# A change to a kernel

A Trainium2 kernel in raw Bass. Each change is traced through the code before it is run; then its result is given, and at the end why.

## The inputs

From the reference program:

~~~python
D_MODEL = 1024
BATCH = 1
SEQ = 256
DEPTH = 2
GRID_W = 64
CTX_LEN = 256
M_HEADS = 4
M_DQK = 128
M_DV = 256
M_CHUNK = 64
M_QK = M_HEADS * M_DQK
M_V = M_HEADS * M_DV
M_GATES = 2 * 2 * M_HEADS
A_HEADS = 8
A_KV_HEADS = 2
A_GROUP = A_HEADS // A_KV_HEADS
A_HD = 128
A_Q = A_HEADS * A_HD
A_KV = A_KV_HEADS * A_HD
Q_BLOCK = 128
ROPE_THETA = 10000.0
C_WIDTH = D_MODEL
CONV_K = 3
D_FF = 4 * D_MODEL
N_MOD = 6
EPS = 1e-6
COL_SIZES = (M_QK, M_QK, M_V, M_V, M_GATES, A_Q, A_KV, A_KV, C_WIDTH, C_WIDTH, C_WIDTH, D_MODEL, D_MODEL, D_MODEL)
IN_COLS = sum(COL_SIZES)
kernel_name = 'hybrid_mlstm_gqa_shortconv_prefix_block'
_drawn_inputs = setup_inputs
def setup_inputs(seed: int = 0) -> dict:
    key = jax.random.key(seed)
    ks = jax.random.split(key, 24)
    nrm = jax.random.normal
    f32 = jnp.float32
    ib = 0.1 * nrm(ks[8], (DEPTH, 2, 1, M_HEADS), f32)
    fb = 3.0 + jnp.linspace(0.0, 3.0, M_HEADS, dtype=f32)[None, None, None, :] + 0.1 * nrm(ks[9], (DEPTH, 2, 1, M_HEADS), f32)
    return {
        'x': nrm(ks[0], (BATCH, SEQ, D_MODEL), f32),
        'c': nrm(ks[1], (BATCH, D_MODEL), f32),
        'ctx': nrm(ks[2], (BATCH, CTX_LEN, D_MODEL), f32),
        'c_ctx': nrm(ks[3], (D_MODEL,), f32),
        'w_ada': nrm(ks[4], (DEPTH, D_MODEL, N_MOD * D_MODEL), f32) * (0.5 * D_MODEL ** -0.5),
        'b_ada': 0.02 * nrm(ks[5], (DEPTH, N_MOD * D_MODEL), f32),
        'norm1': 1.0 + 0.05 * nrm(ks[6], (DEPTH, D_MODEL), f32),
        'norm2': 1.0 + 0.05 * nrm(ks[7], (DEPTH, D_MODEL), f32),
        'w_in': nrm(ks[10], (DEPTH, D_MODEL, IN_COLS), f32) * D_MODEL ** -0.5,
        'mlstm_gate_b': jnp.concatenate([ib, fb], axis=2),
        'mlstm_norm': 1.0 + 0.05 * nrm(ks[11], (DEPTH, M_V), f32),
        'q_norm': 1.0 + 0.05 * nrm(ks[12], (DEPTH, A_HD), f32),
        'k_norm': 1.0 + 0.05 * nrm(ks[13], (DEPTH, A_HD), f32),
        'conv_w': nrm(ks[14], (DEPTH, CONV_K, C_WIDTH), f32) * CONV_K ** -0.5,
        'w_proj_m': nrm(ks[15], (DEPTH, M_V, D_MODEL), f32) * M_V ** -0.5,
        'w_proj_a': nrm(ks[16], (DEPTH, A_Q, D_MODEL), f32) * A_Q ** -0.5,
        'w_proj_c': nrm(ks[17], (DEPTH, C_WIDTH, D_MODEL), f32) * C_WIDTH ** -0.5,
        'w_out': nrm(ks[18], (DEPTH, D_MODEL, D_MODEL), f32) * D_MODEL ** -0.5,
        'w_up': nrm(ks[19], (DEPTH, D_MODEL, D_FF), f32) * D_MODEL ** -0.5,
        'w_down': nrm(ks[20], (DEPTH, D_FF, D_MODEL), f32) * D_FF ** -0.5,
        'final_norm': 1.0 + 0.05 * nrm(ks[21], (D_MODEL,), f32),
    }
def setup_inputs(seed=0):
    import zlib
    import numpy as np
    out = dict(_drawn_inputs(seed))
    spreads = {}
    factors = {'mlstm_norm': 8.0, 'q_norm': 8.0, 'k_norm': 8.0}
    for name, (base, spread) in spreads.items():
        noise = np.random.default_rng([zlib.crc32(name.encode()), seed]).standard_normal(out[name].shape)
        drawn = base * np.exp(spread * noise) if base else spread * noise
        out[name] = __import__('jax').numpy.asarray(drawn.astype(out[name].dtype))
    for name, factor in factors.items():
        out[name] = (out[name] * factor).astype(out[name].dtype)
    return out
~~~

## The kernel

This version passes the check below. Parts that the changes do not touch are left out, as marked.

~~~python
from contextlib import ExitStack
import numpy as np
import concourse.bass as bass
from concourse import mybir
F32 = mybir.dt.float32
F32R = mybir.dt.float32r
ALU = mybir.AluOpType
ACT = mybir.ActivationFunctionType
AX = mybir.AxisListType.X
P = 128
D = 1024
KT = D // P
DEPTH = 2
CTX = 256
LAT = 256
TOK = CTX + LAT
TT = TOK // P
GRID_W = 64
MH, MQK, MV = 4, 128, 256
AH, AKV, AHD = 8, 2, 128
CONV_K = 3
FF = 4 * D
PC = 256
NB = PC // P
NC = D // PC
EPS = 1e-6
ROPE_THETA = 10000.0
RAW = 3
# ... lines 29 to 34 left out
ROW_ADA, ROW_N1, ROW_N2, ROW_MN, ROW_CONV, ROW_QN, ROW_KN = 0, 48, 56, 64, 72, 96, 97
ROWS = 98
BACK = [1, 0, 3, 2]
def make_constants():
    ident = np.eye(P, dtype=np.float32)
    rot = np.zeros((P, P), np.float32)
# ... lines 41 to 50 left out
    ang = (pos[d // 64][:, :] * inv[d % 32][:, None]).astype(np.float32)
    sel = np.zeros((P, 4, 8), np.float32)
    for g in range(2):
# ... lines 54 to 61 stand in the diff
    elif s < CTX // P:
        out = [(0, P * (s + 1)), (CTX, TOK)]
# ... lines 64 to 71 left out
    at, res = 0, []
# ... lines 73 to 80 left out
def make_plan():
    plan = []
    def panel(kind, l, c, b=0):
        plan.append(dict(k="panel", kind=kind, l=l, c=c, b=b))
    def step(k, l, **kw):
# ... lines 86 to 117 stand in the diff
                step("qrot", l, j=j - 3)
            if 2 <= j <= 6:
                step("qbc", l, j=j - 2)
            if 1 <= j <= 5:
                step("qss", l, j=j - 1)
        seq = [("gate", c // 2, 0) if c % 2 == 0 else ("proj", c // 2, 0) for c in range(2, 8)]
# ... lines 124 to 139 stand in the diff
                step("probs", l, h=i - 1)
            if i < AH:
# ... lines 142 to 144 left out
        for c in range(NC):
            if c:
                panel("gate", l, c, 1)
            panel("proj", l, c, 1)
        for c in range(NC):
# ... lines 150 to 157 stand in the diff
                for j in range(NC - 1):
                    step("msplit", l, j=j)
            panel("proj", l, c, 2)
# ... lines 161 to 177 stand in the diff
    for st in plan:
# ... lines 179 to 187 stand in the diff
        uses[bank] += 1
    start = dict(k="start", l=0, u={})
    for name in range(3):
        use(start, f"par{name}", name)
    for kt in range(KT):
# ... lines 193 to 205 stand in the diff
            use(st, "f", 3)
        elif k == "gate_cols":
# ... lines 208 to 214 left out
        elif k == "value":
            for tt in range(TT) if st["l"] < DEPTH - 1 else range(CTX // P, TT):
                for d in range(2):
                    use(st, (tt, d), (2 * tt + d) % 4)
# ... lines 219 to 224 stand in the diff
            use(st, 0, 0)
# ... lines 226 to 228 left out
        elif k in ("scores", "probs"):
# ... lines 230 to 237 left out
PLAN, NPANELS, NSPLIT = make_plan()
PANELS = [st for st in PLAN if st["k"] == "panel"]
def panel_no(kind, l, c, b=0):
    return next(st["p"] for st in PANELS if (st["kind"], st["l"], st["c"], st["b"]) == (kind, l, c, b))
def trunk(nc, x, c, ctx_in, c_ctx, w_ada, b_ada, norm1, norm2, w_in, gate_b, mnorm, qnorm, knorm, conv_w,
          w_pm, w_pa, w_pc, w_out, w_up, w_down, fnorm, consts, out):
    ctx = ExitStack()
    with ctx:
        place = {}
        base = (nc.sbuf_base + 63) // 64 * 64
        def at(name, shape, dt, offset):
            return nc.alloc_sbuf_tensor_at(name, shape, dt, offset=base + offset)
        K16 = KT * TOK * 4
        o = 0
        xT = at("xT", [P, KT, TOK], F32, o); o += K16
        hH = at("hH", [P, KT, TOK], F32R, o); o += K16
        hL = at("hL", [P, KT, TOK], F32R, o); o += K16
        raw = at("raw", [P, RAW, KT, PC], F32, o); o += RAW * KT * PC * 4
        wH = at("wH", [P, 2, KT, PC], F32R, o); o += 2 * KT * PC * 4
        wL = at("wL", [P, 2, KT, PC], F32R, o); o += 2 * KT * PC * 4
        Y = o
# ... lines 259 to 261 left out
        rows = {n: at(n, [16, TOK], F32, Y + i * TOK * 4) for i, n in enumerate(names)}
# ... lines 263 to 272 left out
        T = o
        vaug = at("vaug", [P, TT, MH, MV + 1], F32, T)
        EP = at("EP", [P, 2, EPW], F32, T + 16448)
# ... lines 276 to 313 stand in the diff
        gain = at("gain", [P, KT, 2], F32, o); o += 64
        amax = at("amax", [P, 4], F32, o); o += 32
# ... lines 316 to 324 stand in the diff
            return ctx.enter_context(nc.semaphore(name))
# ... lines 326 to 328 left out
        s_raw = [sem(f"raw_loaded{i}") for i in range(RAW)]
        s_out = sem("out_stored")
        wH_ready = sem("weights_high_ready")
        wL_ready = sem("weights_rest_ready")
        panel_done = sem("panel_done")
        slot_free = [sem(f"slot_free{i}") for i in range(2)]
        full = [sem(f"bank_full{i}") for i in range(4)]
        free = [sem(f"bank_free{i}") for i in range(4)]
        s_const = sem("constants_ready")
        s_silu = sem("silu_ready")
        s_cexp = sem("c_exp_ready")
        s_xt = sem("x_turned")
        s_par = sem("params_ready")
# ... lines 342 to 347 stand in the diff
        ot_ready = sem("h_turned_scaled")
        wLv_ready = sem("weights_rest_vector_ready")
        sq_ready = sem("squares_ready")
        sq_used = sem("squares_used")
        hf_ready = sem("h_float_ready")
        hH_ready = sem("h_high_ready")
        h_ready = sem("h_ready")
# ... lines 355 to 357 left out
        wgH_ready = sem("gate_w_high_ready")
        wg_ready = sem("gate_w_ready")
        g_ready = sem("gates_tok_ready")
# ... lines 361 to 386 left out
        gate_exp = sem("gate_exp_ready")
# ... lines 388 to 397 left out
        def cols(l):
            return slice(0, TOK) if l < DEPTH - 1 else slice(CTX, TOK)
# ... lines 400 to 418 left out
        y_no, h_no = {}, {}
        n_y = n_h_ = n_x = 0
        x_no = {}
        for st in PLAN:
# ... lines 423 to 435 left out
            elif k == "panel" and st["kind"] in ("wo", "down"):
                x_no[l, st["kind"], st["b"], st["c"]] = n_x; n_x += 1
# ... lines 438 to 449 stand in the diff
                br = "mac"[b]
# ... lines 451 to 455 left out
            n = 2 if kind == "up" else 1
# ... lines 457 to 463 stand in the diff
            b, n = u
            eng.wait_ge(full[b], n + 1)
            return pc[:, b, :]
        n_fin = KT * 2 * DEPTH
# ... lines 468 to 476 stand in the diff
            sp.dma_start(con[:, :], consts).then_inc(s_small, 16)
# ... lines 478 to 489 left out
            for st in PLAN:
# ... lines 491 to 502 left out
                if st["k"] != "panel":
# ... lines 504 to 515 stand in the diff
                sp.wait_ge(f_ready, tt + 1)
                sp.dma_start(ov[:, tt, :], f_out[:, tt, :]).then_inc(s_out, 16)
            sp.wait_ge(s_out, 32)
        @block.tensor
        def _(pe):
            def claim(u):
                b, n = u
                if n:
                    pe.wait_ge(free[b], n)
                return pc[:, b, :]
            def filled(ins, u):
                ins.then_inc(full[u[0]], 1)
            def run_panel(st):
                p, kind, l = st["p"], st["kind"], st["l"]
# ... lines 530 to 548 stand in the diff
                    for tt in range(TT):
                        dst = pp[:, slot, tt // 2, (tt % 2) * PC:(tt % 2 + 1) * PC]
# ... lines 551 to 571 left out
            for st in PLAN:
# ... lines 573 to 575 left out
                elif k == "start":
# ... lines 577 to 582 left out
                    for kt in range(KT):
                        b = claim(u[f"x{kt}"])
# ... lines 585 to 627 stand in the diff
                    for name, g in (("i", 0), ("f", 1)):
# ... lines 629 to 759 left out
                elif k == "final":
                    for i in range(4):
                        b = claim(u[i])
                        pe.wait_ge(hf_ready, n_fin + 4 * (i % 2) + 4)
                        tt, half = i // 2, i % 2
# ... lines 765 to 769 left out
        def _(act):
            def split(st):
# ... lines 772 to 790 stand in the diff
                        split(nx)
                    kind, p, c_, b_ = st["kind"], st["p"], st["c"], st["b"]
                    slot = p % 2
# ... lines 794 to 844 left out
                    elif kind == "up":
                        act.wait_ge(panel_done, p + 1)
                        no = y_no[l, "up", b_, c_]
                        act.wait_ge(y_ready, no)
                        act.activation(y_tmp[:, :, ts_], src, ACT.Relu).then_inc(up_ready, 1)
# ... lines 850 to 874 stand in the diff
                    t0 = 0 if j == 0 else cols(l).start // P
                    act.activation(q_sd.rearrange("p (b t) -> p b t", b=NB)[:, :, t0:TT],
                                   b[:, 0:NB * TT].rearrange("p (b t) -> p b t", b=NB)[:, :, t0:TT],
                                   ACT.Sqrt, bias=eps).then_inc(qsd_ready, 1)
                elif k == "apply":
                    ts_ = slice(0, TOK) if not (l == DEPTH - 1 and st["n"] == 2) else cols(l)
                    if st["n"] == 2:
                        act.wait_ge(panel_done, panel_no("wo", l, NC - 1) + 1)
                    elif l:
                        act.wait_ge(panel_done, panel_no("up", l - 1, NC - 1, 3) + 1)
                    for kt in range(KT):
# ... lines 886 to 900 stand in the diff
                    h = st["h"]
# ... lines 902 to 905 left out
                    for d in range(2):
                        b = bank(act, u[f"m{d}"])
                        for s, row in enumerate(packed(l, d)):
                            for a, e, off in row:
                                last = act.activation(EP[:, d, off:off + e - a], b[:, a:e], ACT.Exp, scale=-1.0,
                                                      bias=g_col[:, d, s, d * MH + h:d * MH + h + 1])
# ... lines 912 to 961 left out
                elif k == "msplit":
                    j = st["j"]
                    act.wait_ge(m_ready, (l * 3 + 2) * NC + j + 1)
                    act.wait_ge(panel_done, panel_no("gate", l, NC - 1, 2) + 1)
                    act.activation(hH[:, 2 * j:2 * j + 2, cols(l)], merged[:, 2 * j:2 * j + 2, cols(l)],
# ... lines 967 to 972 stand in the diff
            def split(st):
                p, s = st["p"], st["s"]
                pool.wait_ge(wH_ready, s + 1)
                pool.tensor_tensor(wL[:, s % 2, 0:KP, :], raw[:, p % RAW, 0:KP, :], wH[:, s % 2, 0:KP, :].bitcast(F32),
                                   ALU.subtract).then_inc(wL_ready, 1)
# ... lines 978 to 988 stand in the diff
                    kind, c_, b_ = st["kind"], st["c"], st["b"]
# ... lines 990 to 998 left out
                    elif kind == "cc" and c_ == 0:
# ... lines 1000 to 1002 left out
                        pool.memset(c_u[:, :, :, LAT + 1:LAT + 2], 0.0).then_inc(cpad, 1)
                    elif kind == "cb":
                        y_rest(y_no[l, "c", c_], y_tmp[:, :, ts_], slice(2 * c_, 2 * c_ + 2), ts_)
                    elif kind == "up":
# ... lines 1007 to 1019 stand in the diff
                        pool.memset(rows["ones"][0:8, :], 1.0).then_inc(orow, 1)
                elif k == "weigh":
                    h = st["h"]
                    pool.wait_ge(P_ready, l * MH + h + 1)
# ... lines 1024 to 1045 left out
        def _(dve):
            count = [0]
            def link(ins):
                count[0] += 1
                ins.then_inc(dchain, 1)
                dve.wait_ge(dchain, count[0])
            def start_link(ins):
                count[0] += 1
                ins.then_inc(dchain, 1)
            def freed(ins, u):
                ins.then_inc(free[u[0]], 1)
            def split(st):
                p, s = st["p"], st["s"]
                dve.wait_ge(wH_ready, s + 1)
                dve.tensor_tensor(wL[:, s % 2, KP:KT, :], raw[:, p % RAW, KP:KT, :], wH[:, s % 2, KP:KT, :].bitcast(F32),
                                  ALU.subtract).then_inc(wLv_ready, 1)
            n_norm = 0
            for st in PLAN:
                k, l, u = st["k"], st["l"], st["u"]
                if k == "start":
# ... lines 1066 to 1076 left out
                    dve.tensor_copy(c2[:, :, 1], pars[2][:, 8:16]).then_inc(s_par, 1)
                    dve.wait_ge(s_par, 2)
                    dve.sem_inc(s_par, 1)
                    dve.wait_ge(s_cexp, 1)
# ... lines 1081 to 1086 stand in the diff
                    for kt in range(KT - 4, KT):
                        dve.wait_ge(free[u[f"x{kt}"][0]], u[f"x{kt}"][1] + 1)
                    dve.sem_inc(s_xt, KT)
                elif k == "panel":
# ... lines 1091 to 1094 left out
                    slot = p % 2
                    ts_ = cols(l)
# ... lines 1097 to 1111 stand in the diff
                        done = mv_ready if kind == "mv" else av_ready
                        dve.tensor_copy(dst, pp[:, slot, :, :].rearrange("p b (t n) -> p (b t) n", t=2)).then_inc(done, 1)
                        dve.wait_ge(done, MH * l + c_ + 1 if kind == "mv" else l + 1)
                        dve.sem_inc(slot_free[slot], 1)
                    elif kind == "proj":
                        dve.wait_ge(panel_done, p + 1)
                        dst = merged[:, 2 * c_:2 * c_ + 2, ts_] if b_ == 0 else gs[:, :, ts_]
# ... lines 1119 to 1165 left out
                    elif kind in ("wo", "down"):
# ... lines 1167 to 1176 left out
                                    start_link(i)
                        i.then_inc(x_ready, 1)
# ... lines 1179 to 1192 stand in the diff
                    ts_ = slice(0, TOK) if full_ else cols(l)
# ... lines 1194 to 1199 left out
                    for kt in range(KT):
                        link(dve.tensor_tensor(n_t[:, kt % 2, ts_], xT[:, kt, ts_], n_r[:, ts_], ALU.mult))
                        if kt >= 4:
                            dve.wait_ge(h_ready, h_no[l, n] + kt - 3)
                        for hs, v in hv:
                            i = dve.tensor_scalar(n_h[:, kt % 4, hs], n_t[:, kt % 2, hs], gain[:, kt, v:v + 1],
                                                  modT[:, l, sh + kt, v:v + 1], ALU.mult, ALU.add)
# ... lines 1207 to 1219 stand in the diff
                    dve.sem_inc(free[u["g"][0]], 1)
                    dve.tensor_copy(rows["g_back"][:, 0:CTX], rows["g_rows"][:, CTX - 1::-1]).then_inc(gr_ready, 1)
                    dve.tensor_copy(rows["g_back"][:, CTX:TOK], rows["g_rows"][:, TOK - 1:CTX - 1:-1]).then_inc(gr_ready, 1)
                elif k == "gate_sel":
                    R = {n: t[0:8, :] for n, t in rows.items()}
                    dve.wait_ge(s_wg, 80 * (l + 1))
                    b = bank(dve, u["f"])
                    freed(dve.tensor_scalar(R["f_pre"], b[0:8, :], gb[0:8, 1:2], None, ALU.add), u["f"])
# ... lines 1228 to 1233 stand in the diff
                    dve.wait_ge(orow, l + 1)
                    link(dve.tensor_tensor_scan(R["F_run"], R["ones"], R["log_f"], 0.0, ALU.mult, ALU.add))
# ... lines 1236 to 1243 left out
                    for nm, fr in (("M_back", "M_run"), ("a_back", "a_run")):
# ... lines 1245 to 1247 left out
                            start_link(i)
# ... lines 1249 to 1254 stand in the diff
                elif k == "gate_cols":
# ... lines 1256 to 1375 left out
                elif k == "probs":
# ... lines 1377 to 1383 left out
                    dve.sem_inc(pT_ready, 1)
                elif k == "final":
                    ts_ = cols(DEPTH)
                    for kt in range(KT):
# ... lines 1388 to 1395 stand in the diff
                        if i % 2 == 0:
                            start_link(j)
                            dve.wait_ge(dchain, count[0])
# ... lines 1399 to 1412 left out
def kernel(**inputs):
# ... lines 1414 to 1419 left out
    for name in _INS:
        a = _np.ascontiguousarray(inputs[name])
        arrays[f"in_{name}"] = a
        args.append(nc.dram_tensor(f"in_{name}", a.shape, _mybir.dt.from_np(a.dtype), kind="ExternalInput").ap())
    arrays["constants"] = make_constants()
    args.append(nc.dram_tensor("constants", (P, CONST_COLS), F32, kind="ExternalInput").ap())
    args.append(nc.dram_tensor("out", (1, LAT, D), F32, kind="ExternalOutput").ap())
    trunk(nc, *args)
    return _run(nc, [arrays], core_ids=[0]).results[0]["out"]
~~~

## The check

Each version is built for the chip and then run in the instruction-level simulator with its race detector on. The run must end, and the outputs must be finite and agree with the reference within bounds. A version can fail by a data race, a semaphore race, a deadlock, NaN or inf, wrong values, a read of memory that it has not written, or a refusal by the build. The simulator fills memory that was never written with NaN and refuses most reads of bytes that still belong to an earlier tile. The race detector takes semaphore waits and drains, with what follows from them, as order. Queue order serves between TensorE's matmuls and transposes, except in the row-tile case below; on another engine it does not order a compute instruction's write after an earlier compute instruction's read, whatever the distance. It also counts as data races, when nothing orders them, two engines on one PSUM bank and 32-partition quadrant, reads included; two matmuls from different row tiles of one tiling mode into one bank and quadrant; and two Pool instructions in which different Q7 cores both read or both write the same 16 partitions, the cores being counted from each operand's start partition. A wait on an engine's compute instruction covers its earlier compute instructions. Most reads of SBUF or PSUM bytes last written under another tensor's name are refused, padding included.

## Change 1, to the kernel above

~~~diff
--- before.py
+++ after.py
@@ -54,8 +54,10 @@
         for dr in range(2):
             for h in range(MH):
                 sel[dr * 8 + g * 4 + h, g * 2 + dr, dr * 4 + h] = 1.0
-    return np.concatenate([ident, rot, np.cos(ang), np.sin(ang), sel.reshape(P, 32)], axis=1).astype(np.float32)
-CONST_COLS = P + P + LAT + LAT + 32
+    add = np.zeros((P, 2), np.float32)
+    add[[0, 2], 0] = add[[1, 3], 1] = 1.0
+    return np.concatenate([ident, rot, np.cos(ang), np.sin(ang), sel.reshape(P, 32), add], axis=1).astype(np.float32)
+CONST_COLS = P + P + LAT + LAT + 32 + 2
 def spans(l, d, s):
     if d == 0:
         out = [(P * s, TOK)]
@@ -86,32 +88,52 @@
         plan.append(dict(k=k, l=l, **kw))
     def ada(l, a, b):
         for c in range(a, b):
+            if c % NC == 0:
+                settle()
             panel("ada", l, c)
-    ada(0, 0, 8)
+            if c % NC == NC - 1:
+                owed.append((l, c // NC))
+    def settle():
+        while owed:
+            l, m = owed.pop(0)
+            step("adaturn", l, m=m)
+    owed = []
     for l in range(DEPTH):
         more = l < DEPTH - 1
-        step("ss", l, n=1)
-        if l:
-            ada(l, 4, 8)
-        step("spread", l, n=1)
+        if l == 0:
+            for j in range(NC):
+                step("squares", l, n=1, j=j)
+            ada(0, 0, 8)
+        else:
+            ada(l, 3, 8)
+        settle()
         step("apply", l, n=1)
         step("gate_tok", l)
         panel("mk", l, 0)
-        step("gate_rows", l)
+        step("gate_sel", l)
         panel("mk", l, 1)
-        step("gate_sel", l)
+        step("gate_exp", l)
         panel("mq", l, 0)
+        step("gate_scan", l)
         panel("mq", l, 1)
+        step("gate_e", l)
+        panel("mv", l, 0)
+        step("gate_e2", l)
+        panel("mv", l, 1)
         step("gate_cols", l)
-        for h in range(MH):
-            panel("mv", l, h)
+        panel("mv", l, 2)
+        panel("mv", l, 3)
         for h in range(MH):
             step("weigh", l, h=h)
             panel("mo", l, h)
             ada(l, 8 + h, 9 + h)
+            if h:
+                step("turn", l, h=h - 1)
             step("value", l, h=h)
-            step("turn", l, h=h)
-        stream = [("ak", 0), ("aq", 0), ("aq", 1), ("aq", 2), ("aq", 3), ("av", 0), ("gate", 0), ("proj", 0)]
+        panel("av", l, 0)
+        settle()
+        step("turn", l, h=MH - 1)
+        stream = [("ak", 0), ("aq", 0), ("aq", 1), ("aq", 2), ("aq", 3), ("gate", 0), ("proj", 0)]
         for j, (kind, c) in enumerate(stream):
             panel(kind, l, c)
             if j >= 3:
@@ -124,16 +146,20 @@
         for i in range(AH + 2):
             if i < 6:
                 panel(seq[i][0], l, seq[i][1], 0)
-                ada(l, 12 + i, 13 + i)
+                settle()
+                if i == 0:
+                    step("qrot", l, j=4)
+                if i % 2:
+                    ada(l, 12 + i // 2, 13 + i // 2)
             elif i == 6:
-                ada(l, 18, 19)
                 panel("gate", l, 0, 1)
             elif i == 7:
-                ada(l, 19, 20)
-                if more:
-                    ada(l + 1, 0, 1)
-            elif more:
-                ada(l + 1, i - 7, i - 6)
+                ada(l, 15, 17)
+                settle()
+            elif i == 8:
+                ada(l, 17, 18)
+            elif i == 9:
+                ada(l, 18, 19)
             if i >= 2:
                 step("attend", l, h=i - 2)
             if 1 <= i <= AH:
@@ -150,8 +176,6 @@
             panel("cc", l, c)
             panel("cu", l, c)
             panel("cb", l, c)
-            if more and c == 0:
-                ada(l + 1, 3, 4)
         for c in range(NC):
             panel("gate", l, c, 2)
             if c == NC - 1:
@@ -161,17 +185,22 @@
         step("msplit", l, j=NC - 1)
         for c in range(NC):
             panel("wo", l, c)
-        step("ss", l, n=2)
-        ada(l, 20, 24)
-        step("spread", l, n=2)
+            if c:
+                step("squares", l, n=2, j=c - 1)
+        step("squares", l, n=2, j=NC - 1)
+        ada(l, 19, 24)
+        settle()
         step("apply", l, n=2)
         for g in range(FF // D):
             for c in range(NC):
                 panel("up", l, c, g)
+            if more and g < 3:
+                ada(l + 1, g, g + 1)
             for c in range(NC):
                 panel("down", l, c, g)
-    step("ss", DEPTH, n=1)
-    step("spread", DEPTH, n=1)
+                if g == FF // D - 1 and c:
+                    step("squares", l + 1, n=1, j=c - 1)
+        step("squares", l + 1, n=1, j=NC - 1)
     step("final", DEPTH)
     p = s = 0
     uses = [0, 0, 0, 0]
@@ -179,9 +208,8 @@
         if st["k"] == "panel":
             st["p"] = p
             p += 1
-            if st["kind"] != "ada":
-                st["s"] = s
-                s += 1
+            st["s"] = s
+            s += 1
         st["u"] = {}
     def use(st, name, bank):
         st["u"][name] = (bank, uses[bank])
@@ -193,13 +221,14 @@
         use(start, f"x{kt}", kt % 4)
     for st in plan:
         k = st["k"]
-        if k == "ss":
+        if k == "squares" and st["j"] == 0:
             use(st, "ss", 3)
-        elif k == "spread":
-            use(st, "r", 2)
+            norm_use = st["u"]
+        elif k == "squares":
+            st["u"] = norm_use
+        elif k == "adaturn":
+            use(st, 0, 2)
         elif k == "gate_tok":
-            use(st, "g", 0)
-        elif k == "gate_rows":
             use(st, "g", 1)
         elif k == "gate_sel":
             use(st, "i", 2)
@@ -219,6 +248,8 @@
         elif k == "turn":
             use(st, 0, 0)
             use(st, 1, 1)
+        elif k == "gate_scan":
+            st["u"] = next(q for q in plan if q["k"] == "gate_sel" and q["l"] == st["l"])["u"]
         elif k == "qss":
             use(st, 0, 3)
         elif k == "qbc":
@@ -276,38 +307,40 @@
         sig_o = at("sig_o", [P, 2, NB, TOK], F32, T + 26688)
         y_tmp = at("y_tmp", [P, NB, TOK], F32, T + 34944)
         junk = at("junk", [P, MV], F32, T + 39040)
-        g_tok = at("g_tok", [P, TT, 16], F32, T + 40064)
         g_col = at("g_col", [P, 4, TT, 8], F32, T + 40320)
         mstat = at("mstat", [P, TT, 6], F32, T + 40832)
         mss = at("mss", [P, TT], F32, T + 40960)
         mrs = at("mrs", [P, TT], F32, T + 41024)
         w_gate = at("w_gate", [P, KT, 16], F32, T + 41088)
-        wgH = at("wgH", [P, KT, 16], F32R, T + 41600)
-        wgL = at("wgL", [P, KT, 16], F32R, T + 42112)
-        gb = at("gb", [8, 2], F32, T + 42624)
+        wgH = at("wgH", [P, KT, P], F32R, T + 26688)
+        wgL = at("wgL", [P, KT, P], F32R, T + 30784)
+        gb = at("gb", [8, 2], F32, T + 41600)
         v_a = at("v_a", [P, TT, PC], F32, T)
         k_a = at("k_a", [P, NB, TOK], F32, T + 4096)
         q_a = at("q_a", [P, AH, TOK], F32, T + 8192)
         pr = at("pr", [P, 6 * 256], F32, T + 24576)
         prT = at("prT", [P, 6 * 256], F32, T + 30720)
         q_sq = at("q_sq", [P, NB, TOK], F32, T + 30720)
-        q_t = at("q_t", [P, NB, LAT], F32, T + 40960)
+        q_t = at("q_t", [P, NB, LAT], F32, T + 36864)
         c_sb = at("c_sb", [P, NB, TOK], F32, T)
         c_u = at("c_u", [P, NB, 2, LAT + 2], F32, T + 4096)
         c_acc = at("c_acc", [P, NB, 2, LAT], F32, T + 8256)
-        n_sq = at("n_sq", [P, 2, TOK], F32, T)
-        n_t = at("n_t", [P, 2, TOK], F32, T + 6144)
-        n_h = at("n_h", [P, 4, TOK], F32, T + 10240)
-        f_out = at("f_out", [P, 2, D], F32, T + 20480)
+        n_sq = at("n_sq", [P, 2, 2, TOK], F32, T)
+        n_r = at("n_r", [P, TOK], F32, T + 8192)
+        n_t = at("n_t", [P, 2, TOK], F32, T + 10240)
+        n_h = at("n_h", [P, 4, TOK], F32, T + 14336)
+        f_out = at("f_out", [P, 2, D], F32, T + 22528)
         par_rows = [at(f"par_rows{i}", [P, P], F32, T + 30720 + 512 * i) for i in range(3)]
-        o = T + 43008
+        o = T + 41664
         gs = at("gs", [P, NB, TOK], F32, o); o += NB * TOK * 4
         con = at("con", [P, CONST_COLS], F32, o); o += (CONST_COLS * 4 + 31) // 32 * 32
         small = at("small", [P, 32], F32, o); o += 128
         mean_d, mean_h, eps = small[:, 0:1], small[:, 1:2], small[:, 2:3]
-        n_sd, n_rs = small[:, 4:8], small[:, 8:12]
         q_sd, q_rs = small[:, 16:24], small[:, 24:32]
-        pars = [at(f"pars{i}", [P, P], F32, o + 512 * i) for i in range(3)]; o += 1536
+        pars = [at(f"pars{i}", [P, P if i < 2 else 24], F32, o + 512 * i) for i in range(3)]; o += 1120
+        ada_rows = at("ada_rows", [4, D], F32, o); o += 4 * D
+        c_win = at("c_win", [P, KT * 4 + P], F32R, o); o += 640
+        cHL = c_win[:, 0:KT * 4].rearrange("p (k n) -> p k n", n=4)
         modT = at("modT", [P, 2, 48, 2], F32, o); o += 768
         c2 = at("c2", [P, KT, 2], F32, o); o += 64
         c2e = at("c2e", [P, KT, 2], F32, o); o += 64
@@ -316,9 +349,10 @@
         anb = at("anb", [P, 4], F32, o); o += 32
         asum = at("asum", [P, 4], F32, o); o += 32
         ars = at("ars", [P, 4], F32, o); o += 32
+        pairs = con[:, CONST_COLS - 2:CONST_COLS]
         ident, rot = con[:, 0:P], con[:, P:2 * P]
         ropeC, ropeS = con[:, 2 * P:2 * P + LAT], con[:, 2 * P + LAT:2 * P + 2 * LAT]
-        sel = con[:, 2 * P + 2 * LAT:CONST_COLS].rearrange("p (g m) -> p g m", g=4)
+        sel = con[:, 2 * P + 2 * LAT:CONST_COLS - 2].rearrange("p (g m) -> p g m", g=4)
         pp = ctx.enter_context(nc.psum_tensor("pp", [P, 2, NB, TOK], F32))
         pc = ctx.enter_context(nc.psum_tensor("pc", [P, 4, TOK], F32))
         def sem(name):
@@ -342,6 +376,11 @@
         x_ready = sem("x_pair_ready")
         sd_ready = sem("deviation_ready")
         rs_ready = sem("reciprocal_ready")
+        ada_copied = sem("ada_rows_copied")
+        mod_ready = sem("modulation_ready")
+        s_cz = sem("c_window_zeroed")
+        cH_ready = sem("c_high_ready")
+        wgz_ready = sem("gate_w_zeroed")
         qsd_ready = sem("q_deviation_ready")
         qrs_ready = sem("q_reciprocal_ready")
         mrs_ready = sem("h_deviation_ready")
@@ -438,12 +477,10 @@
         taken = [no for key, no in sorted(y_no.items(), key=lambda kv: kv[1]) if key[1] != "a"]
         yf_of = {no: i for i, no in enumerate(taken)}
         def x_needed(st):
-            l, n = st["l"], st["n"]
-            if l == 0 and n == 1:
-                return 0
+            l, n, j = st["l"], st["n"], st["j"]
             if n == 2:
-                return x_no[l, "wo", 0, NC - 1] + 1
-            return x_no[l - 1, "down", FF // D - 1, NC - 1] + 1
+                return x_no[l, "wo", 0, j] + 1
+            return x_no[l - 1, "down", FF // D - 1, j] + 1
         def operand(st):
             kind, l, c, b = st["kind"], st["l"], st["c"], st["b"]
             if kind == "proj":
@@ -457,7 +494,7 @@
             return hH, hL, h_ready, lambda kt: h_no[l, n] + kt + 1
         def next_panel(st):
             p = st["p"] + 1
-            return PANELS[p] if p < NPANELS and "s" in PANELS[p] else None
+            return PANELS[p] if p < NPANELS else None
         def raw_arrived(eng, p):
             eng.wait_ge(s_raw[p % RAW], 16 * (p // RAW + 1))
         def bank(eng, u, what=None):
@@ -468,9 +505,9 @@
         dchain = sem("vector_chain")
         def spans_tt(l):
             return list(range(TT)) if l < DEPTH - 1 else list(range(CTX // P, TT))
-        def norm_tiles(st):
+        def norm_cols(st):
             only_latent = st["l"] == DEPTH or (st["l"] == DEPTH - 1 and st["n"] == 2)
-            return range(CTX // P, TT) if only_latent else range(TT)
+            return slice(CTX, TOK) if only_latent else slice(0, TOK)
         block = ctx.enter_context(nc.Block())
         @block.sync
         def _(sp):
@@ -504,12 +541,8 @@
                     continue
                 p = st["p"]
                 if p >= RAW:
-                    old = PANELS[p - RAW]
-                    if "s" in old:
-                        sp.wait_ge(wL_ready, old["s"] + 1)
-                        sp.wait_ge(wLv_ready, old["s"] + 1)
-                    else:
-                        sp.wait_ge(panel_done, old["p"] + 1)
+                    sp.wait_ge(wL_ready, p - RAW + 1)
+                    sp.wait_ge(wLv_ready, p - RAW + 1)
                 sp.dma_start(raw[:, p % RAW, :, :], panel_source(st)).then_inc(s_raw[p % RAW], 16)
             ov = out[0].rearrange("(t p) d -> p t d", p=P)
             for tt in range(2):
@@ -530,19 +563,19 @@
                 slot = p % 2
                 if p >= 2:
                     pe.wait_ge(slot_free[slot], p // 2)
-                if kind == "ada":
-                    raw_arrived(pe, p)
-                    if p == 0:
-                        pe.wait_ge(s_silu, 1)
-                    for b in range(NB):
-                        for kt in range(KT):
-                            last = pe.matmul(pp[:, slot, b, 0:2], raw[:, p % RAW, kt, b * P:(b + 1) * P], c2[:, kt, :],
-                                             start=kt == 0, stop=kt == KT - 1)
-                    last.then_inc(panel_done, 1)
-                    return
                 ws = st["s"] % 2
                 pe.wait_ge(wL_ready, st["s"] + 1)
                 pe.wait_ge(wLv_ready, st["s"] + 1)
+                if kind == "ada":
+                    if p == 0:
+                        pe.wait_ge(s_silu, 2)
+                    for kt in range(KT):
+                        four = c_win[:, 4 * kt:4 * kt + P]
+                        for part in (wH, wL):
+                            last = pe.matmul(pp[:, slot, 0, 0:PC], four, part[:, ws, kt, :],
+                                             start=kt == 0 and part is wH, stop=kt == KT - 1 and part is wL)
+                    last.then_inc(panel_done, 1)
+                    return
                 hi, lo, ready, need = operand(st)
                 if kind in ("mv", "av"):
                     pe.wait_ge(ready, need(KT - 1))
@@ -585,43 +618,36 @@
                         for tt in range(TT):
                             last = pe.transpose(b[:, tt * P:(tt + 1) * P], x_in[:, tt, kt * P:(kt + 1) * P], ident)
                         filled(last, u[f"x{kt}"])
-                elif k == "ss":
-                    b = claim(u["ss"])
-                    if n_norm == 0:
+                elif k == "squares":
+                    j = st["j"]
+                    b = claim(u["ss"]) if j == 0 else pc[:, u["ss"][0], :]
+                    if n_norm == 0 and j == 0:
                         pe.wait_ge(s_const, 3)
-                    for kt in range(KT):
-                        pe.wait_ge(sq_ready, n_norm * KT + kt + 1)
-                        tts = norm_tiles(st)
-                        for tt in tts:
-                            last = pe.matmul(b[:, tt:tt + 1], n_sq[:, kt % 2, tt * P:(tt + 1) * P], mean_d,
-                                             start=kt == 0 and tt == tts[0], stop=kt == KT - 1, skip_group_check=True)
-                        if kt < KT - 1:
-                            last.then_inc(sq_used, 1)
-                    filled(last, u["ss"])
-                    n_norm += 1
-                elif k == "spread":
-                    b = claim(u["r"])
-                    pe.wait_ge(rs_ready, n_norm)
-                    for tt in norm_tiles(st):
-                        last = pe.matmul(b[:, tt * P:(tt + 1) * P], n_rs[:, tt:tt + 1].to_broadcast([P, P]), ident,
+                    pe.wait_ge(sq_ready, n_norm * NC + j + 1)
+                    ts_ = norm_cols(st)
+                    for i in range(2):
+                        last = pe.matmul(b[:, ts_], mean_d.to_broadcast([P, P]), n_sq[:, j % 2, i, ts_],
+                                         start=j == 0 and i == 0, stop=j == NC - 1 and i == 1)
+                    if j < NC - 1:
+                        last.then_inc(sq_used, 1)
+                    else:
+                        filled(last, u["ss"])
+                        n_norm += 1
+                elif k == "adaturn":
+                    b = claim(u[0])
+                    pe.wait_ge(ada_copied, 6 * NC * l + NC * (st["m"] + 1))
+                    for i in range(KT):
+                        last = pe.matmul(b[:, 2 * i:2 * i + 2], ada_rows[:, i * P:(i + 1) * P], pairs[0:4, :],
                                          start=True, stop=True)
-                    filled(last, u["r"])
+                    filled(last, u[0])
                 elif k == "gate_tok":
                     b = claim(u["g"])
                     pe.wait_ge(wg_ready, l + 1)
-                    pe.wait_ge(h_ready, h_no[l, 1] + KT)
-                    for tt in range(TT):
-                        for kt in range(KT):
-                            dst, hs = b[:, tt * 16:(tt + 1) * 16], slice(tt * P, (tt + 1) * P)
-                            pe.matmul(dst, hH[:, kt, hs], wgH[:, kt, :], start=kt == 0, stop=False)
-                            pe.matmul(dst, hH[:, kt, hs], wgL[:, kt, :], start=False, stop=False)
-                            last = pe.matmul(dst, hL[:, kt, hs], wgH[:, kt, :], start=False, stop=kt == KT - 1)
-                    filled(last, u["g"])
-                elif k == "gate_rows":
-                    b = claim(u["g"])
-                    pe.wait_ge(g_ready, l + 1)
-                    for tt in range(TT):
-                        last = pe.transpose(b[0:16, tt * P:(tt + 1) * P], g_tok[:, tt, :], ident)
+                    for kt in range(KT):
+                        pe.wait_ge(h_ready, h_no[l, 1] + kt + 1)
+                        pe.matmul(b[:, :], wgH[:, kt, :], hH[:, kt, :], start=kt == 0, stop=False)
+                        pe.matmul(b[:, :], wgH[:, kt, :], hL[:, kt, :], start=False, stop=False)
+                        last = pe.matmul(b[:, :], wgL[:, kt, :], hH[:, kt, :], start=False, stop=kt == KT - 1)
                     filled(last, u["g"])
                 elif k == "gate_sel":
                     pe.wait_ge(gr_ready, 3 * l + 3)
@@ -772,19 +798,21 @@
                 p, s = st["p"], st["s"]
                 raw_arrived(act, p)
                 if s >= 2:
-                    act.wait_ge(panel_done, [q["p"] for q in PANELS if q.get("s") == s - 2][0] + 1)
+                    act.wait_ge(panel_done, p - 1)
                 act.activation(wH[:, s % 2, :, :], raw[:, p % RAW, :, :], ACT.Copy).then_inc(wH_ready, 1)
             def y_high(no, src, kts, ts_):
                 act.wait_ge(yf_ready, yf_of[no] + 1)
                 act.activation(yH[:, kts, ts_], src, ACT.Copy).then_inc(yH_ready, 1)
-            n_norm = n_hf = n_m = 0
-            if "s" in PANELS[0]:
-                split(PANELS[0])
+            n_norm = n_hf = 0
             for st in PLAN:
                 k, l, u = st["k"], st["l"], st["u"]
                 if k == "start":
                     act.wait_ge(s_par, 3)
                     act.activation(c2e[:, :, :], c2[:, :, :], ACT.Exp, scale=-1.0).then_inc(s_cexp, 1)
+                    act.wait_ge(s_silu, 1)
+                    act.wait_ge(s_cz, 1)
+                    act.activation(cHL[:, :, 0:2], c2[:, :, :], ACT.Copy).then_inc(cH_ready, 1)
+                    split(PANELS[0])
                 elif k == "panel":
                     nx = next_panel(st)
                     if nx:
@@ -850,25 +878,21 @@
                         act.wait_ge(up_ready, (l * 4 + b_) * NC + c_ + 1)
                         act.sem_inc(slot_free[slot], 1)
                         y_high(no, y_tmp[:, :, ts_], slice(2 * c_, 2 * c_ + 2), ts_)
-                elif k == "ss":
-                    need = x_needed(st)
-                    if need == 0:
+                elif k == "squares":
+                    j, ts_ = st["j"], norm_cols(st)
+                    if l == 0 and st["n"] == 1:
                         act.wait_ge(s_xt, KT)
                     else:
-                        act.wait_ge(x_ready, need)
-                    ts_ = slice(0, TOK) if l < DEPTH and not (l == DEPTH - 1 and st["n"] == 2) else cols(DEPTH)
-                    for kt in range(KT):
-                        if kt >= 2:
-                            act.wait_ge(sq_used, n_norm * (KT - 1) + kt - 1)
-                        elif n_norm:
-                            act.wait_ge(sq_used, n_norm * (KT - 1))
-                        act.activation(n_sq[:, kt % 2, ts_], xT[:, kt, ts_], ACT.Square).then_inc(sq_ready, 1)
-                    n_norm += 1
-                    b = bank(act, u["ss"])
-                    t0 = norm_tiles(st)[0]
-                    if n_norm == 1:
-                        act.wait_ge(s_const, 3)
-                    act.activation(n_sd[:, t0:TT], b[:, t0:TT], ACT.Sqrt, bias=eps).then_inc(sd_ready, 1)
+                        act.wait_ge(x_ready, x_needed(st))
+                    if n_norm or j >= 2:
+                        act.wait_ge(sq_used, n_norm * (NC - 1) + max(j - 1, 0))
+                    act.activation(n_sq[:, j % 2, :, ts_], xT[:, 2 * j:2 * j + 2, ts_], ACT.Square).then_inc(sq_ready, 1)
+                    if j == NC - 1:
+                        n_norm += 1
+                        b = bank(act, u["ss"])
+                        if n_norm == 1:
+                            act.wait_ge(s_const, 3)
+                        act.activation(n_r[:, ts_], b[:, ts_], ACT.Sqrt, bias=eps).then_inc(sd_ready, 1)
                 elif k == "qss":
                     j = st["j"]
                     b = bank(act, u[0])
@@ -886,15 +910,16 @@
                         act.wait_ge(hf_ready, n_hf + 1)
                         act.activation(hH[:, kt, ts_], n_h[:, kt % 4, ts_], ACT.Copy).then_inc(hH_ready, 1)
                         n_hf += 1
-                    n_m += KT
                     if st["n"] == 1:
                         act.wait_ge(s_wg, 80 * (l + 1))
-                        act.activation(wgH[:, :, :], w_gate[:, :, :], ACT.Copy).then_inc(wgH_ready, 1)
-                elif k == "gate_sel":
+                        act.wait_ge(wgz_ready, 2 * l + 2)
+                        act.activation(wgH[:, :, 0:16], w_gate[:, :, :], ACT.Copy).then_inc(wgH_ready, 1)
+                elif k == "gate_exp":
                     act.wait_ge(fneg_ready, l + 1)
                     act.activation(rows["f_exp"][0:8, :], rows["f_neg"][0:8, :], ACT.Exp).then_inc(fln_ready, 1)
                     act.wait_ge(fln_ready, 2 * l + 1)
                     act.activation(rows["f_exp"][0:8, :], rows["f_exp"][0:8, :], ACT.Ln, bias=1.0).then_inc(fln_ready, 1)
+                elif k == "gate_e":
                     act.wait_ge(erow_ready, l + 1)
                     act.activation(rows["e_run"][0:8, :], rows["e_run"][0:8, :], ACT.Exp).then_inc(eexp_ready, 1)
                 elif k == "weigh":
@@ -967,6 +992,7 @@
                                    ACT.Copy).then_inc(hH_ready, 1)
         @block.gpsimd
         def _(pool):
+            pool.memset(c_win[:, :].bitcast(F32), 0.0).then_inc(s_cz, 1)
             pool.memset(mean_d, 1.0 / D).then_inc(s_const, 1)
             pool.memset(mean_h, 1.0 / AHD).then_inc(s_const, 1)
             pool.memset(eps, EPS).then_inc(s_const, 1)
@@ -978,11 +1004,11 @@
             def y_rest(no, src, kts, ts_):
                 pool.wait_ge(yH_ready, no + 1)
                 pool.tensor_tensor(yL[:, kts, ts_], src, yH[:, kts, ts_].bitcast(F32), ALU.subtract).then_inc(y_ready, 1)
-            n_hH = 0
-            n_chain = 0
             for st in PLAN:
                 k, l, u = st["k"], st["l"], st["u"]
-                if k == "panel":
+                if k == "start":
+                    split(PANELS[0])
+                elif k == "panel":
                     nx = next_panel(st)
                     if nx:
                         split(nx)
@@ -1007,13 +1033,20 @@
                         y_rest(y_no[l, "up", b_, c_], y_tmp[:, :, ts_], slice(2 * c_, 2 * c_ + 2), ts_)
                 elif k == "apply":
                     ts_ = slice(0, TOK) if not (l == DEPTH - 1 and st["n"] == 2) else cols(l)
+                    if st["n"] == 1:
+                        if l:
+                            pool.wait_ge(panel_done, panel_no("down", l - 1, NC - 1, FF // D - 1) + 1)
+                        else:
+                            pool.wait_ge(s_par, 3)
+                        for t in (wgH, wgL):
+                            pool.memset(t[:, :, :].bitcast(F32), 0.0).then_inc(wgz_ready, 1)
                     for kt in range(KT):
                         pool.wait_ge(hH_ready, h_no[l, st["n"]] + kt + 1)
                         pool.tensor_tensor(hL[:, kt, ts_], n_h[:, kt % 4, ts_], hH[:, kt, ts_].bitcast(F32),
                                            ALU.subtract).then_inc(h_ready, 1)
                     if st["n"] == 1:
                         pool.wait_ge(wgH_ready, l + 1)
-                        pool.tensor_tensor(wgL[:, :, :], w_gate[:, :, :], wgH[:, :, :].bitcast(F32),
+                        pool.tensor_tensor(wgL[:, :, 0:16], w_gate[:, :, :], wgH[:, :, 0:16].bitcast(F32),
                                            ALU.subtract).then_inc(wg_ready, 1)
                         pool.wait_ge(h_ready, h_no[l, 1] + KT)
                         pool.memset(vaug[:, :, :, MV:MV + 1], 1.0).then_inc(vones, 1)
@@ -1081,6 +1114,10 @@
                     link(dve.tensor_scalar(c2e[:, :, :], c2e[:, :, :], 1.0, None, ALU.add))
                     link(dve.reciprocal(c2e[:, :, :], c2e[:, :, :]))
                     dve.tensor_tensor(c2[:, :, :], c2[:, :, :], c2e[:, :, :], ALU.mult).then_inc(s_silu, 1)
+                    dve.wait_ge(cH_ready, 1)
+                    dve.tensor_tensor(cHL[:, :, 2:4], c2[:, :, :], cHL[:, :, 0:2].bitcast(F32),
+                                      ALU.subtract).then_inc(s_silu, 1)
+                    split(PANELS[0])
                     for kt in range(KT):
                         b = bank(dve, u[f"x{kt}"])
                         freed(dve.tensor_copy(xT[:, kt, :], b[:, :]), u[f"x{kt}"])
@@ -1097,15 +1134,12 @@
                     src = pp[:, slot, :, ts_]
                     if kind == "ada":
                         dve.wait_ge(panel_done, p + 1)
-                        half = dict(scalar2=0.5, op1=ALU.mult) if 8 <= c_ < 12 else dict(scalar2=None)
-                        start_link(dve.tensor_scalar(out=modT[:, l, 2 * c_, :], in0=pp[:, slot, 0, 0:2],
-                                                     scalar1=pars[l][:, ROW_ADA + 2 * c_:ROW_ADA + 2 * c_ + 1],
-                                                     op0=ALU.add, **half))
-                        dve.tensor_scalar(out=modT[:, l, 2 * c_ + 1, :], in0=pp[:, slot, 1, 0:2],
-                                          scalar1=pars[l][:, ROW_ADA + 2 * c_ + 1:ROW_ADA + 2 * c_ + 2],
-                                          op0=ALU.add, **half).then_inc(slot_free[slot], 1)
-                        dve.wait_ge(dchain, count[0])
-                        dve.wait_ge(slot_free[slot], p // 2 + 1)
+                        i = c_ % NC
+                        if i == 0 and l + c_:
+                            dve.wait_ge(mod_ready, 6 * l + c_ // NC)
+                        dve.tensor_copy(ada_rows[:, i * PC:(i + 1) * PC], pp[0:4, slot, 0, 0:PC]).then_inc(ada_copied, 1)
+                        dve.wait_ge(ada_copied, 6 * NC * l + c_ + 1)
+                        dve.sem_inc(slot_free[slot], 1)
                     elif kind in ("mv", "av"):
                         dve.wait_ge(panel_done, p + 1)
                         dst = vaug[:, :, c_, 0:MV] if kind == "mv" else v_a[:, :, :]
@@ -1179,14 +1213,24 @@
                         dve.wait_ge(dchain, count[0])
                         dve.wait_ge(x_ready, n + 1)
                         dve.sem_inc(slot_free[slot], 1)
-                elif k == "ss":
-                    t0 = norm_tiles(st)[0]
-                    n_norm += 1
-                    dve.wait_ge(sd_ready, n_norm)
-                    dve.sem_inc(free[u["ss"][0]], 1)
-                    dve.reciprocal(n_rs[:, t0:TT], n_sd[:, t0:TT]).then_inc(rs_ready, 1)
-                elif k == "spread":
-                    n_r, u_r = bank(dve, u["r"]), u["r"]
+                elif k == "adaturn":
+                    m = st["m"]
+                    b = bank(dve, u[0])
+                    dst = modT[:, l, KT * m:KT * (m + 1), :]
+                    bias = pars[l][:, ROW_ADA + KT * m:ROW_ADA + KT * (m + 1)].unsqueeze(2).to_broadcast([P, KT, 2])
+                    freed(dve.tensor_tensor(dst, b[:, 0:2 * KT].rearrange("p (k v) -> p k v", v=2), bias, ALU.add), u[0])
+                    dve.wait_ge(free[u[0][0]], u[0][1] + 1)
+                    if m == 2:
+                        dve.tensor_scalar(dst, dst, 0.5, None, ALU.mult).then_inc(mod_ready, 1)
+                    else:
+                        dve.sem_inc(mod_ready, 1)
+                elif k == "squares":
+                    if st["j"] == NC - 1:
+                        n_norm += 1
+                        ts_ = norm_cols(st)
+                        dve.wait_ge(sd_ready, n_norm)
+                        dve.sem_inc(free[u["ss"][0]], 1)
+                        link(dve.reciprocal(n_r[:, ts_], n_r[:, ts_]))
                 elif k == "apply":
                     n = st["n"]
                     full_ = not (l == DEPTH - 1 and n == 2)
@@ -1207,13 +1251,7 @@
                             if (hs, v) != hv[-1]:
                                 start_link(i)
                         i.then_inc(hf_ready, 1)
-                    dve.sem_inc(free[u_r[0]], 1)
                 elif k == "gate_tok":
-                    b = bank(dve, u["g"])
-                    dve.tensor_copy(g_tok[:, :, :], b[:, 0:TT * 16].rearrange("p (t n) -> p t n", t=TT)).then_inc(g_ready, 1)
-                    dve.wait_ge(g_ready, l + 1)
-                    dve.sem_inc(free[u["g"][0]], 1)
-                elif k == "gate_rows":
                     b = bank(dve, u["g"])
                     dve.tensor_copy(rows["g_rows"][:, :], b[0:16, :]).then_inc(gr_ready, 1)
                     dve.wait_ge(gr_ready, 3 * l + 1)
@@ -1228,6 +1266,8 @@
                     dve.wait_ge(free[u["f"][0]], u["f"][1] + 1)
                     dve.scalar_tensor_tensor(out=R["f_neg"], in0=R["f_pre"], scalar=-1.0, in1=R["f_pre"],
                                              op0=ALU.mult, op1=ALU.min).then_inc(fneg_ready, 1)
+                elif k == "gate_scan":
+                    R = {n: t[0:8, :] for n, t in rows.items()}
                     dve.wait_ge(fln_ready, 2 * l + 2)
                     link(dve.scalar_tensor_tensor(out=R["log_f"], in0=R["f_pre"], scalar=0.0, in1=R["f_exp"],
                                                   op0=ALU.min, op1=ALU.subtract))
@@ -1249,6 +1289,8 @@
                         else:
                             i.then_inc(cols_in, 1)
                     dve.wait_ge(dchain, count[0])
+                elif k == "gate_e2":
+                    R = {n: t[0:8, :] for n, t in rows.items()}
                     dve.wait_ge(eexp_ready, l + 1)
                     dve.tensor_copy(R["e_back"][:, 0:CTX], R["e_run"][:, CTX - 1::-1]).then_inc(cols_in, 1)
                     dve.tensor_copy(R["e_back"][:, CTX:TOK], R["e_run"][:, TOK - 1:CTX - 1:-1]).then_inc(cols_in, 1)
@@ -1388,8 +1430,6 @@
                         dve.scalar_tensor_tensor(out=xT[:, kt, ts_], in0=xT[:, kt, ts_],
                                                  scalar=pars[2][:, 16 + kt:17 + kt], in1=n_r[:, ts_],
                                                  op0=ALU.mult, op1=ALU.mult).then_inc(hf_ready, 1)
-                    dve.wait_ge(hf_ready, n_fin + KT)
-                    dve.sem_inc(free[u_r[0]], 1)
                     for i in range(4):
                         b = bank(dve, u[i])
                         j = dve.tensor_copy(f_out[:, i // 2, (i % 2) * 512:(i % 2 + 1) * 512], b[:, :])
~~~

### Trace

1. Hunks in order.
 - Constants: two columns `add`; `CONST_COLS` becomes 802.
 - Plan: `squares` steps per pair, `adaturn`, gate chain cut into sel/exp/scan/e/e2, `turn` h-1 after `mo` h, `av` before the last turn, `qrot` 4 later, ada panels moved.
 - Every panel gets `s`, equal to `p`. Banks: squares 3, adaturn 2, gate_tok 1.
 - SBUF: `wgH`/`wgL` widened onto `sig_o`; `n_sq` widened; `q_t`, `n_t`, `n_h`, `f_out` moved; `pars[2]` shortened; `n_r`, `ada_rows`, `c_win` added.
 - Semaphores: `ada_copied`, `mod_ready`, `s_cz`, `cH_ready`, `wgz_ready`.
 - SP, PE, Act, Pool and DVE bodies follow these.

2. Ada arithmetic. `four = c_win[:, 4 * kt:4 * kt + P]`: kt=0 gives 0:128, kt=3 12:140, kt=7 28:156, within 160. Columns 0,1 hold high parts, 2,3 the rests. Later columns give output rows 4 and up, which nobody reads. The wH and wL products are summed, 16 matmuls, start only on the first. `add[[0, 2], 0] = add[[1, 3], 1] = 1.0` sums rows 0+2 and 1+3, so the two vectors come back whole. Output is 256 fp32 in one bank.

3. Who writes `c_win`? Pool zeroes all 160 columns (`s_cz`). Act waits `s_silu` 1 and `s_cz` 1, then writes 0:2. DVE waits `cH_ready` 1, writes 2:4 and raises `s_silu` to 2. PE waits 2. All bytes are written under that name, and the chain is transitive. The F32R zeros come through a bitcast memset; the Trainium skill does not say whether a builder objects, and zero is exact in either form.

4. Start order: does a cycle exist? DVE raises `s_silu`, waits `cH_ready`; Act gives it and then does `split(PANELS[0])`, needing only the raw load. Pool and DVE then split slot 0, and DVE goes on to the x copies. PE's transposes need only their loads and banks. Nothing waits backward. The placement of `x_in` is left out; the list from T on does not hold it.

5. Split slots. Act for p waits `panel_done` p-1, i.e. panel p-2 complete, which itself had wL complete. p=2 waits 1. SP for p=3 waits `wL_ready` and `wLv_ready` 1, and those follow Act's read of raw. Closed by `sp.wait_ge(wLv_ready, p - RAW + 1)`.

6. `ada_rows` reuse. Layer 0 c=0..3 make `ada_copied` 4; adaturn m=0 waits 0+4. c=4 waits `mod_ready` 1, raised after the bank was filled, so PE has read the rows. Middle: c=12 waits 3, meaning m=2 is halved. Last: c=20 waits 5. Layer 1 c=0 waits 6. Plan order: c=12,13,14 at i=1,3,5; 15,16 at i=7 with settle inside before 16; 17, 18 at i=8,9; 19..23 after wo. Layer 1: 0,1,2 in g=0,1,2, then 3..7. Every c is issued once and each group settles before the next group begins.

7. `modT` visibility on DVE. The add frees bank 2 and DVE waits that count; for m=2 the in-place halving is waited for at c=12, before wo reads it. Other groups are covered by the `free` wait. Group m=2 is c=8..11, the old halved range. `bias` broadcasts 8 columns to (8,2), matching `dst`.

8. Squares. Does the two-slot `n_sq` race? `sq_used` rises for j=0,1,2. First norm: j=2 waits 1, j=3 waits 2. Second norm: j=0 and j=1 wait 3, j=2 waits 4. Slot 1's last reader, j=3, is covered because Act waited for the full bank before its Sqrt. `sq_ready` targets are 1..4, then 5..8. Matmul with `mean_d.to_broadcast([P, P])` puts the mean in every row, 512 columns, one bank. Only j=0 claims; the other steps share its dictionary, and no other bank 3 user lies between.

9. `x_needed`: j=0 of n=2 waits for wo panel 0; j=3 for wo 3. DVE at that panel needs Act's split of the next panel, issued before Act's squares step, and PE's panel, which also precedes that squares step in the plan, so there is no cycle. For layer 1 and the final norm the down panels of g=3 serve. The latent-only slices match `cols`.

10. `n_r`: Act writes, `sd_ready`, DVE frees the bank and links the reciprocal. Next overwrite: Act has waited `x_ready` from DVE, later than the previous apply. Dropping the final `hf_ready` wait: `f_out` at T+22528..30720 touches neither `n_r` nor xT. Closed.

11. T overlaps. `n_sq` 0..8192, `n_r` to 10240, `n_t` to 14336, `n_h` to 22528. `vaug` ends at 16448; its memset waits `h_ready` for all kt, which follows every norm read. `wgH` 26688..30784, `wgL` to 34880, below `y_tmp` 34944. Layer 0 overlaps `par_rows`, closed by `s_par` 3; layer 1 waits the last down panel. `sig_o` is written after a mo panel, whose PE work is after gate_tok.

12. Gate projection: Pool zeroes (`wgz_ready` 2, then 4), Act writes 0:16, Pool subtracts after `wgH_ready`. PE waits `wg_ready`. Rows 0..15 of bank 1 equal the formerly transposed gates. Bank g is freed after `gr_ready` 3l+1.

13. Gate split: Act's Exp/Ln, then DVE scan, Act's exp, DVE reversals, each producer earlier in plan. `gate_scan` borrows gate_sel's dictionary for bank 2; no adaturn falls between.

14. `q_t` 36864..38912 now lies on `y_tmp`. Could it be written while Pool's y_rest of turn 3 reads? Qrot 0 comes after panel aq2. Pool's split for aq0 follows that y_rest; PE needs `wL_ready`, so anyone past aq0's `panel_done` is after the read. The qrot lines are left out. Qrot 4 precedes heads 6 and 7.

15. `av` before turn 3: DVE writes `v_a` over `vaug` after `panel_done` of av, issued after value 3 on PE, where matmuls complete in order. Turn h-1 still precedes value h and mo h+1, and `sig_o` has two slots; its waits are left out.

16. Space: -1344 in T, +32, -416, +4096, +640, net 3008 bytes; the total cannot be formed because the Y region is left out. `pars[2]` is read only to column 23; its copy is left out.

17. No fault follows from the printed lines. The riskiest new access is the wide `wgH`/`wgL` on shared bytes, closed by `pool.wait_ge(panel_done, ...)` and `act.wait_ge(wgz_ready, 2 * l + 2)`. The residue is in left-out waits, the copy into `pars[2]` and the space total. The forecast is a pass.

Verdict before the run: it passes the check (chance of passing: 77 in 100).

### Result

The version passed the check.

## Why change 1 passed

A near version deadlocked:

~~~text
DeadlockException: Deadlock detected!
simulate(): machine quiescent with 27 timeline(s) still parked — deadlock:
  core 0 I-1015: parked on SemWait { wait: SyncWait { sync_type: semaphore, id: 110, ant_name: Some("slot_free0"), wait_mode: sem_ge_imm, wait_value: Some(3), wait_reg: None }, receive_overhead_ns: 12 }
  core 0 I-13979: parked on SemWait { wait: SyncWait { sync_type: semaphore, id: 109, ant_name: Some("panel_done"), wait_mode: sem_ge_imm, wait_value: Some(7), wait_reg: None }, receive_overhead_ns: 8 }
[cut]
~~~

From that version to this one:

~~~diff
--- before.py
+++ after.py
@@ -89,4 +89,6 @@
     def ada(l, a, b):
         for c in range(a, b):
+            if c % NC == 0:
+                settle()
             panel("ada", l, c)
             if c % NC == NC - 1:
@@ -175,6 +177,4 @@
             panel("cu", l, c)
             panel("cb", l, c)
-            if more and c < 3:
-                ada(l + 1, c, c + 1)
         for c in range(NC):
             panel("gate", l, c, 2)
@@ -195,4 +195,6 @@
             for c in range(NC):
                 panel("up", l, c, g)
+            if more and g < 3:
+                ada(l + 1, g, g + 1)
             for c in range(NC):
                 panel("down", l, c, g)
~~~

The place most easily broken is the reuse of `ada_rows`, which holds one group of four ada panels. At the first panel of each later group DVE runs `dve.wait_ge(mod_ready, 6 * l + c_ // NC)`. DVE itself raises `mod_ready`, in `adaturn`, so the plan must place that step before the panel. The `settle()` under `if c % NC == 0:` in `ada` does so; the rule comes from the code.

The near version lacked it. `ada(0, 0, 8)` then put both turns after c=7, so DVE stops at panel 4 waiting for `mod_ready` 1, which it would raise only later. Panels 0 and 2 have freed slot 0 and panel 4 has not. PE at panel 6 waits `slot_free0` for 6 // 2 = 3, as printed. The wait on `panel_done` 7 fits Act's split of panel 8, `p - 1`, likely. The DVE wait is in no printed message line.

Moving the ada panels removes a second deadlock of the same kind (not run). In the convolution loop, layer 1 c=0 would need `mod_ready` 6 with only groups 0 to 3 of layer 0 turned, because c=19 to 23 follow `wo`. Here they sit in the feed-forward loop, after the `settle()` that turns group 5.

On a chip. No chip run of this version is shown, and a pass in the simulator leaves that open.

The trace in hindsight. The forecast was right. Step 6 decided it: it followed `ada_copied` and `mod_ready` through both layers and found each group turned before the next group's first copy, the order the near version broke. It did not spell out that a late turn would make DVE wait on itself. Steps 14, 15 and 16 leaned on left-out lines: the qrot body, the `sig_o` waits, the Y region and the copy into `pars[2]`. Step 3 left the bitcast memset of F32R open and step 4 the place of `x_in`. The pass settles these for the build and the simulator only.

To carry over. When a staging buffer is drained by a later plan step on the same engine that waits before refilling it, walk the plan across each group boundary, early calls for the next layer included, and check that the drain step precedes the refill.
